# A change to a kernel

A Trainium2 kernel in Tile for eight cores. Each change is traced through the code before it is run; then its result is given, and at the end why.

## The inputs

From the reference program:

~~~python
D_MODEL = 1024
BATCH = 1
SEQ = 2048
DEPTH = 1
D_MIX = D_MODEL
D_CONV = D_MIX // 2
CONV_HEADS = 8
CONV_WIDTH = 3
D_POOL = D_MIX - D_CONV
POOL_WINDOWS = (2, 4, 8, 16)
N_POOL_GROUPS = len(POOL_WINDOWS)
D_POOL_GROUP = D_POOL // N_POOL_GROUPS
D_IN_PROJ = 3 * D_CONV + D_POOL
N_EXPERT_GROUPS = 4
EXPERTS_PER_GROUP = 8
N_EXPERTS = N_EXPERT_GROUPS * EXPERTS_PER_GROUP
TOP_K = 2
D_EXPERT = D_MODEL // 2
EXPERT_BLOCK = 128
D_PLE = 256
DEEPNORM_ALPHA = (2 * DEPTH) ** 0.25
DEEPNORM_BETA = (8 * DEPTH) ** -0.25
LN_EPS = 1e-5
kernel_name = "hybrid_conv_pool_hmoe_encoder"
_drawn_inputs = setup_float32
def setup_float32(seed: int = 0) -> dict:
    key = jax.random.key(0)
    ks = jax.random.split(key, 32)
    L, D = DEPTH, D_MODEL
    def nrm(k, shape, scale):
        return jax.random.normal(k, shape, jnp.float32) * scale
    return {
        "x": nrm(ks[0], (BATCH, SEQ, D), 1.0),
        "p": nrm(ks[1], (DEPTH, BATCH, SEQ, D_PLE), 1.0),
        "ln0_g": 1.0 + nrm(ks[2], (D,), 0.02),
        "ln0_b": nrm(ks[3], (D,), 0.02),
        "w_in": nrm(ks[4], (L, D, D_IN_PROJ), D ** -0.5),
        "b_in": nrm(ks[5], (L, D_IN_PROJ), 0.02),
        "conv_w": nrm(ks[6], (L, CONV_WIDTH, D_CONV), CONV_WIDTH ** -0.5),
        "pool_w": nrm(ks[7], (L, N_POOL_GROUPS, D_POOL_GROUP, D_POOL_GROUP), D_POOL_GROUP ** -0.5),
        "pool_scale": 1.0 + nrm(ks[8], (L, D_POOL), 0.02),
        "w_o": nrm(ks[9], (L, D_MIX, D), DEEPNORM_BETA * D_MIX ** -0.5),
        "ln1_g": 1.0 + nrm(ks[10], (L, D), 0.02),
        "ln1_b": nrm(ks[11], (L, D), 0.02),
        "w_router_group": nrm(ks[12], (L, D, N_EXPERT_GROUPS), D ** -0.5),
        "b_router_group": nrm(ks[13], (L, N_EXPERT_GROUPS), 0.01),
        "w_router_expert": nrm(ks[14], (L, N_EXPERT_GROUPS, D, EXPERTS_PER_GROUP), D ** -0.5),
        "b_router_expert": nrm(ks[15], (L, N_EXPERT_GROUPS, EXPERTS_PER_GROUP), 0.01),
        "w1": nrm(ks[16], (L, N_EXPERTS, D, D_EXPERT), D ** -0.5),
        "w3": nrm(ks[17], (L, N_EXPERTS, D, D_EXPERT), D ** -0.5),
        "w2": nrm(ks[18], (L, N_EXPERTS, D_EXPERT, D), DEEPNORM_BETA * D_EXPERT ** -0.5),
        "w_ple_gate": nrm(ks[19], (L, D, D), D ** -0.5),
        "b_ple_gate": nrm(ks[20], (L, D), 0.02),
        "w_ple_proj": nrm(ks[21], (L, D_PLE, D), DEEPNORM_BETA * D_PLE ** -0.5),
        "ln2_g": 1.0 + nrm(ks[22], (L, D), 0.02),
        "ln2_b": nrm(ks[23], (L, D), 0.02),
    }
def setup_float32(seed=0):
    import zlib
    import numpy as np
    out = dict(_drawn_inputs(seed))
    spreads = {}
    factors = {'b_in': 14.907,
     'pool_scale': 16.711,
     'b_router_group': 26.774,
     'b_router_expert': 21.541,
     'b_ple_gate': 29.364,
     'ln2_g': 22.755,
     'ln2_b': 23.357,
     'ln0_b': 4.147}
    for name, (base, spread) in spreads.items():
        noise = np.random.default_rng([zlib.crc32(name.encode()), seed]).standard_normal(out[name].shape)
        drawn = base * np.exp(spread * noise) if base else spread * noise
        out[name] = __import__('jax').numpy.asarray(drawn.astype(out[name].dtype))
    for name, factor in factors.items():
        out[name] = (out[name] * factor).astype(out[name].dtype)
    return out
def setup_inputs():
    return {k: jnp.asarray(v).astype(jnp.bfloat16) for k, v in setup_float32(0).items()}
~~~

## The kernel

This version passes the check below.

~~~python
import numpy as np
import concourse.bass as bass
import concourse.tile as tile
from concourse import mybir
from concourse.kernels.custom_comms.mesh import tile_mesh_allgather_device, tile_mesh_alltoall_device
F32 = mybir.dt.float32
BF = mybir.dt.bfloat16
I32 = mybir.dt.int32
U32 = mybir.dt.uint32
F16 = mybir.dt.float16
OP = mybir.AluOpType
ACT = mybir.ActivationFunctionType
AX = mybir.AxisListType
ALPHA = float(2 ** 0.25)
EPS = 1e-5
RG = [list(range(8))]
WINDOWS = (2, 4, 8, 16)
def input_shard_spec():
    return {"p": (None, None, ("core_a", "core_b", "hbm"), None)}
def _tables():
    t = np.arange(128)
    cols = {}
    parts = []
    off = 0
    def put(name, a):
        nonlocal off
        a = np.asarray(a, np.float32)
        parts.append(a)
        cols[name] = (off, off + a.shape[1])
        off += a.shape[1]
    put("ident", np.eye(128))
    put("ltri", (t[:, None] < t[None, :]).astype(np.float32))
    put("iota", np.broadcast_to(np.arange(128), (128, 128)))
    put("vals", t[:, None] + np.arange(8)[None, :] * 128 + 1)
    put("rmask", np.broadcast_to((np.arange(32) % 8 != 0), (128, 32)))
    sel = np.zeros((8, 32, 4), np.float32)
    for c in range(8):
        for g in range(4):
            sel[c, g * 8 + c, g] = 1.0
    core = np.zeros((8, 4 * 16 + 2), np.float32)
    for c in range(8):
        pos = c * 256 + np.concatenate([np.arange(8), np.arange(248, 256)])
        for g, w in enumerate(WINDOWS):
            left = w // 2
            right = w - 1 - left
            cnt = np.minimum(pos + right + 1, 2048) - np.maximum(pos - left, 0)
            core[c, 0:32].reshape(4, 8)[g] = (w / cnt.astype(np.float32))[:8]
            core[c, 32:64].reshape(4, 8)[g] = (w / cnt.astype(np.float32))[8:]
        core[c, 64] = 0.0 if c == 0 else 1.0
        core[c, 65] = 0.0 if c == 7 else 1.0
    return np.concatenate(parts, axis=1).astype(np.float32), cols, core, sel
def kernel(tc, ins, outs):
    nc = tc.nc
    V, S, G, T = nc.vector, nc.scalar, nc.gpsimd, nc.tensor
    out = outs[0]
    pid = nc.partition_id()
    tab, cols, core, sel = _tables()
    tab_d = nc.inline_tensor(tab, name="tab")
    core_d = nc.inline_tensor(core, name="coretab")
    sel_d = nc.inline_tensor(sel, name="seltab")
    import contextlib
    es = contextlib.ExitStack()
    with es:
        cp = es.enter_context(tc.tile_pool(name="const", bufs=1))
        wp = es.enter_context(tc.tile_pool(name="wts", bufs=12))
        xr = es.enter_context(tc.tile_pool(name="xr", bufs=1))
        sb = es.enter_context(tc.tile_pool(name="sb", bufs=2))
        sm = es.enter_context(tc.tile_pool(name="small", bufs=2))
        dp = es.enter_context(tc.tile_pool(name="dram", bufs=1, space=bass.MemoryType.DRAM))
        pp = es.enter_context(tc.tile_pool(name="psum", bufs=8, space=bass.MemoryType.PSUM))
        def bank(shape, dt, name):
            return pp.tile(shape, dt, name=name, tag="b")
        x = ins["x"]
        xt = [cp.tile([128, 1024], BF, name=f"x{h}", tag="xs", bufs=2) for h in range(2)]
        xh = sb.tile([128, 1024], BF, name="xh", tag="t2", bufs=3)
        ct = cp.tile([128, tab.shape[1]], F32, name="ct")
        x0d = nc.sync.dma_start(out=xt[0][:], in_=x[0, bass.ds(pid * 256, 128), :])
        nc.scalar.dma_start(out=xh[0:8, :], in_=x[0, bass.ds((pid * 256 + 2040) % 2048, 8), :])
        nc.scalar.dma_start(out=xh[8:16, :], in_=x[0, bass.ds((pid * 256 + 256) % 2048, 8), :])
        x1d = nc.sync.dma_start(out=xt[1][:], in_=x[0, bass.ds(pid * 256 + 128, 128), :])
        nc.sync.dma_start(out=ct[:], in_=tab_d[:, :])
        def C(name):
            a, b = cols[name]
            return ct[:, a:b]
        stg = cp.tile([48, 128], BF, name="stg")
        r0 = 0
        for src in (ins["ln0_g"][:], ins["ln0_b"][:], ins["b_in"][0, :], ins["pool_scale"][0, :]):
            n_ = src.shape[0] // 128
            (nc.sync if r0 < 16 else nc.scalar).dma_start(out=stg[r0:r0 + n_, :], in_=src.rearrange("(k p) -> k p", p=128))
            r0 += n_
        nc.scalar.dma_start(out=stg[36:48, :], in_=ins["conv_w"][0].rearrange("j (c p) -> (j c) p", p=128))
        fv = cp.tile([128, 48], F32, name="fv")
        g0T, b0T, binT, pscT = fv[:, 0:8], fv[:, 8:16], fv[:, 16:32], fv[:, 32:36]
        cwf = fv[:, 36:48].rearrange("p (j c) -> p j c", c=4)
        def rowvec(name, src, n=1024, eng=G, **kw):
            t_ = cp.tile([128, n], BF, name=name, **kw)
            eng.dma_start(out=t_[:], in_=src.unsqueeze(0).broadcast_to([128, n]))
            return t_
        paced = [x0d, x1d]
        def w_dma(dst, src):
            i = nc.sync.dma_start(out=dst, in_=src)
            if len(paced) >= 2:
                tc.add_manual_dep(i.ins, paced[-2].ins.name, mybir.DependencyInfo(mybir.DependencyClass.Sync, mybir.DependencyReason.DATA), reason="pace weights")
            paced.append(i)
        def load_w(src, name):
            t_ = wp.tile([128, 4096], BF, name=name, tag="w")
            w_dma(t_[:].rearrange("p (a n) -> p a n", n=src.shape[-1]), src)
            return t_
        win = {}
        for u in (3, 0, 2, 1):
            win[u] = load_w(ins["w_in"][0, :, u * 512:(u + 1) * 512].rearrange("(k p) n -> p k n", p=128), f"win{u}")
        crt = cp.tile([128, 66], F32, name="crt")
        G.dma_start(out=crt[:], in_=core_d[bass.ds(pid, 1), :].broadcast_to([128, 66]))
        pw = cp.tile([128, 4, 128], BF, name="pw")
        G.dma_start(out=pw[:], in_=ins["pool_w"][0].rearrange("g c d -> c g d"))
        wo = [load_w(ins["w_o"][0, u * 512:(u + 1) * 512, :].rearrange("(k p) n -> p k n", p=128), f"wo{u}") for u in range(2)]
        g0R = rowvec("g0R", ins["ln0_g"][:], tag="gb", bufs=2)
        b0R = rowvec("b0R", ins["ln0_b"][:], tag="gb", bufs=2)
        g1R = rowvec("g1R", ins["ln1_g"][0, :], eng=nc.sync)
        b1R = rowvec("b1R", ins["ln1_b"][0, :], eng=nc.sync)
        wrb = cp.tile([128, 8, 36], BF, name="wrb")
        nc.sync.dma_start(out=wrb[:, :, 0:4], in_=ins["w_router_group"][0].rearrange("(k p) g -> p k g", p=128), allow_slow_non_contiguous=True)
        for g in range(4):
            nc.sync.dma_start(out=wrb[:, :, 4 + g * 8:12 + g * 8], in_=ins["w_router_expert"][0, g].rearrange("(k p) e -> p k e", p=128), allow_slow_non_contiguous=True)
        wr = cp.tile([128, 8, 36], F32, name="wr")
        G.tensor_copy(out=wr[:], in_=wrb[:])
        brb = cp.tile([128, 36], BF, name="brb")
        nc.sync.dma_start(out=brb[:, 0:4], in_=ins["b_router_group"][0:1, :].broadcast_to([128, 4]))
        nc.sync.dma_start(out=brb[:, 4:36], in_=ins["b_router_expert"][0].rearrange("g e -> (g e)").unsqueeze(0).broadcast_to([128, 32]))
        br = cp.tile([128, 36], F32, name="br")
        G.tensor_copy(out=br[:], in_=brb[:])
        bgr = cp.tile([1, 1024], BF, name="bgr")
        nc.sync.dma_start(out=bgr[:], in_=ins["b_ple_gate"][0:1, :])
        wpg = [load_w(ins["w_ple_gate"][0, u * 512:(u + 1) * 512, :].rearrange("(k p) n -> p k n", p=128), f"wpg{u}") for u in range(2)]
        wppt = wp.tile([128, 4096], BF, name="wpp", tag="w")
        wpp = wppt[:, 0:2048].rearrange("p (k n) -> p k n", n=1024)
        w_dma(wpp, ins["w_ple_proj"][0].rearrange("(k p) n -> p k n", p=128))
        pt = cp.tile([128, 2, 256], BF, name="pt")
        nc.sync.dma_start(out=pt[:], in_=ins["p"][0, 0].rearrange("(h p) c -> p h c", p=128))
        self_ = cp.tile([32, 4], F32, name="self")
        G.dma_start(out=self_[:], in_=sel_d[bass.ds(pid, 1), :, :].rearrange("o e g -> (o e) g"))
        selb = cp.tile([32, 4], BF, name="selb")
        G.tensor_copy(out=selb[:], in_=self_[:])
        XD = [dp.tile([1024, 1024], BF, name=f"X{h}") for h in range(2)]
        ew = []
        for g in range(4):
            e = pid + g * 8
            w1 = load_w(ins["w1"][0, bass.ds(e, 1), :, :].rearrange("o (k p) n -> p (o k) n", p=128), f"w1_{g}")
            w3 = load_w(ins["w3"][0, bass.ds(e, 1), :, :].rearrange("o (k p) n -> p (o k) n", p=128), f"w3_{g}")
            w2 = load_w(ins["w2"][0, bass.ds(e, 1), :, :].rearrange("o (k p) n -> p (o k) n", p=128), f"w2_{g}")
            ew.append((w1[:].rearrange("p (k n) -> p k n", n=512), w3[:].rearrange("p (k n) -> p k n", n=512), w2[:].rearrange("p (k n) -> p k n", n=1024)))
        g2R = rowvec("g2R", ins["ln2_g"][0, :], eng=nc.sync)
        b2R = rowvec("b2R", ins["ln2_b"][0, :], eng=nc.sync)
        identb = cp.tile([128, 128], BF, name="identb")
        S.copy(out=identb[:], in_=C("ident"))
        ltrib = cp.tile([128, 128], BF, name="ltrib")
        G.tensor_copy(out=ltrib[:], in_=C("ltri"))
        onesb = cp.tile([128, 128], BF, name="onesb")
        G.memset(onesb[:], 1.0)
        def ln_mv(src, mv, n=128):
            st = sm.tile([128, 2, 6], F32, name="st")
            for i in range(2):
                V.bn_stats(out=st[:n, i, :], in_=src[:n, i * 512:(i + 1) * 512])
            V.bn_aggr(out=mv, in_=st[:n, :, :])
        def rsqrt(var, n):
            ve = sm.tile([128, 2, n], F32, name="ve")
            V.tensor_scalar(out=ve[:, 0, :], in0=var, scalar1=EPS, scalar2=None, op0=OP.add)
            it = sm.tile([128, n], I32, name="it")
            V.tensor_scalar(out=it[:], in0=ve[:, 0, :].bitcast(I32), scalar1=1, scalar2=None, op0=OP.logical_shift_right)
            rs = sm.tile([128, n], F32, name="rs")
            V.tensor_scalar(out=rs[:].bitcast(I32), in0=it[:], scalar1=-1.0, scalar2=float(0x5F3759DF), op0=OP.mult, op1=OP.add)
            V.tensor_scalar(out=ve[:, 1, :], in0=ve[:, 0, :], scalar1=-0.5, scalar2=None, op0=OP.mult)
            nt = sm.tile([128, n], F32, name="nt")
            for _ in range(3):
                if n == 1:
                    V.tensor_scalar(out=nt[:], in0=rs[:], scalar1=rs[:, 0:1], scalar2=ve[:, 1, 0:1], op0=OP.mult, op1=OP.mult)
                else:
                    V.tensor_tensor(out=nt[:], in0=rs[:], in1=rs[:], op=OP.mult)
                    V.tensor_tensor(out=nt[:], in0=nt[:], in1=ve[:, 1, :], op=OP.mult)
                V.scalar_tensor_tensor(out=rs[:], in0=nt[:], scalar=1.5, in1=rs[:], op0=OP.add, op1=OP.mult)
            return rs
        x0Tt = xr.tile([128, 4096], BF, name="x0T", tag="sB")
        x0T = x0Tt[:, 0:2176].rearrange("p (k n) -> p k n", n=272)
        mv3 = cp.tile([128, 3, 2], F32, name="mv3")
        V.memset(mv3[:], 1.0)
        for i, (src, n) in enumerate(((xt[0], 128), (xh, 16), (xt[1], 128))):
            ln_mv(src, mv3[:n, i, :], n)
        rs3 = rsqrt(mv3[:, :, 1], 3)
        fp_ = bank([128, 48], BF, "fp_")
        T.transpose(fp_[:], stg[:], identb[:48, :48])
        V.tensor_copy(out=fv[:], in_=fp_[:])
        nb = sm.tile([128, 1], F32, name="nb")
        V.scalar_tensor_tensor(out=nb[:], in0=mv3[:, 2, 0:1], scalar=-1.0, in1=rs3[:, 2:3], op0=OP.mult, op1=OP.mult)
        for i, (src, n) in enumerate(((xt[0], 128), (xh, 16), (xt[1], 128))):
            xn = sb.tile([128, 1024], BF, name="xn", tag="t2", bufs=3)
            if i == 2:
                S.activation(out=xn[:], in_=src[:], func=ACT.Identity, bias=nb[:, 0:1], scale=rs3[:, 2:3])
            else:
                V.tensor_scalar(out=xn[:n, :], in0=src[:n, :], scalar1=mv3[:n, i, 0:1], scalar2=rs3[:n, i:i + 1], op0=OP.subtract, op1=OP.mult)
            for q in range(2):
                tp = bank([128, 4, 128], BF, "tp")
                for k in range(4):
                    T.transpose(tp[:, k, :n], xn[:n, (4 * q + k) * 128:(4 * q + k + 1) * 128], identb[:n, :n])
                for k in range(4):
                    kk = 4 * q + k
                    if i == 1:
                        dst = x0T[:, kk, :].rearrange("p (a b) -> p a b", b=8)[:, 0:34:33, :]
                        sr = tp[:, k, 0:16].rearrange("p (a b) -> p a b", b=8)
                    else:
                        dst = x0T[:, kk, 8 + i * 64:136 + i * 64]
                        sr = tp[:, k, :]
                    if q == 0:
                        S.activation(out=dst, in_=sr, func=ACT.Identity, bias=b0T[:, kk:kk + 1], scale=g0T[:, kk:kk + 1])
                    else:
                        V.tensor_scalar(out=dst, in0=sr, scalar1=g0T[:, kk:kk + 1], scalar2=b0T[:, kk:kk + 1], op0=OP.mult, op1=OP.add)
        ax0 = []
        def resid(h):
            i = 2 * h
            a = cp.tile([128, 1024], F32, name=f"ax0_{h}")
            V.scalar_tensor_tensor(out=a[:], in0=xt[h][:], scalar=mv3[:, i, 0:1], in1=g0R[:], op0=OP.subtract, op1=OP.mult)
            V.scalar_tensor_tensor(out=a[:], in0=a[:], scalar=rs3[:, i:i + 1], in1=b0R[:], op0=OP.mult, op1=OP.add)
            ax0.append(a)
        yTt = xr.tile([128, 8192], BF, name="yT", tag="sA")
        yT = yTt[:, 0:2048].rearrange("p (h k n) -> p h k n", h=2, k=8)
        def zmm(dst, u, c, xs):
            w = win[u][:].rearrange("p (k n) -> p k n", n=512)
            for k in range(8):
                T.matmul(dst, lhsT=w[:, k, c * 128:(c + 1) * 128], rhs=xs[:, k, :], start=(k == 0), stop=(k == 7))
        def mixer(h):
            xs = x0T[:, :, h * 128:h * 128 + 144]
            msk = crt[:, 64 + h:65 + h]
            e0 = 0 if h == 0 else 136
            u4 = sb.tile([128, 4, 144], F32, name="u4", bufs=1)
            for q in range(2):
                up = bank([128, 2, 144], F32, "up")
                for c in range(2):
                    zmm(up[:, c, :], 3, 2 * q + c, xs)
                for c in range(2):
                    S.activation(out=u4[:, 2 * q + c, :], in_=up[:, c, :], func=ACT.Identity, bias=binT[:, 12 + 2 * q + c:13 + 2 * q + c], scale=1.0)
            V.tensor_scalar(out=u4[:, :, e0:e0 + 8], in0=u4[:, :, e0:e0 + 8], scalar1=msk, scalar2=None, op0=OP.mult)
            hh = sb.tile([128, 4, 144], F32, name="hh", bufs=1)
            v = sb.tile([128, 4, 144], F32, name="v", bufs=1)
            y = sb.tile([128, 4, 128], F32, name="y", bufs=1)
            for c in range(4):
                    p_ = bank([128, 3, 144], F32, "pz")
                    for j, u in ((0, 0), (1, 2), (2, 1)):
                        zmm(p_[:, j, :], u, c, xs)
                    S.activation(out=hh[:, c, :], in_=p_[:, 0, :], func=ACT.Identity, bias=binT[:, c:c + 1], scale=1.0)
                    V.scalar_tensor_tensor(out=v[:, c, :], in0=p_[:, 1, :], scalar=binT[:, 8 + c:9 + c], in1=hh[:, c, :], op0=OP.add, op1=OP.mult)
                    V.tensor_scalar(out=v[:, c, e0:e0 + 8], in0=v[:, c, e0:e0 + 8], scalar1=msk, scalar2=None, op0=OP.mult)
                    S.activation(out=y[:, c, :], in_=v[:, c, 7:135], func=ACT.Copy, scale=cwf[:, 0, c:c + 1])
                    V.scalar_tensor_tensor(out=y[:, c, :], in0=v[:, c, 8:136], scalar=cwf[:, 1, c:c + 1], in1=y[:, c, :], op0=OP.mult, op1=OP.add)
                    V.scalar_tensor_tensor(out=y[:, c, :], in0=v[:, c, 9:137], scalar=cwf[:, 2, c:c + 1], in1=y[:, c, :], op0=OP.mult, op1=OP.add)
                    V.scalar_tensor_tensor(out=yT[:, h, c, :], in0=p_[:, 2, 8:136], scalar=binT[:, 4 + c:5 + c], in1=y[:, c, :], op0=OP.add, op1=OP.mult)
            cur, n = u4, 144
            pd = sb.tile([128, 4, 128], BF, name="pd", bufs=1)
            zp = bank([128, 4, 128], F32, "zp")
            te = 0 if h == 0 else 120
            for c, w in enumerate(WINDOWS):
                st_ = w // 2
                n2 = n - st_
                nx = sb.tile([128, 4 - c, n2], F32, name=f"s{w}", bufs=1)
                src = cur[:, :, :] if c == 0 else cur[:, 1:, :]
                V.tensor_tensor(out=nx[:], in0=src[:, :, :n2], in1=src[:, :, st_:st_ + n2], op=OP.add)
                cur, n = nx, n2
                of = 8 - w // 2
                er = crt[:, h * 32 + c * 8:h * 32 + c * 8 + 8]
                V.tensor_tensor(out=nx[:, 0, of + te:of + te + 8], in0=nx[:, 0, of + te:of + te + 8], in1=er, op=OP.mult)
                V.scalar_tensor_tensor(out=pd[:, c, :], in0=nx[:, 0, of:of + 128], scalar=1.0 / w, in1=u4[:, c, 8:136], op0=OP.mult, op1=OP.subtract)
                T.matmul(zp[:, c, :], lhsT=pw[:, c, :], rhs=pd[:, c, :], start=True, stop=True)
            V.tensor_tensor(out=yT[:, h, 4:8, :], in0=zp[:], in1=pscT.unsqueeze(2).broadcast_to([128, 4, 128]), op=OP.mult)
        base = []
        gate8 = []
        mall = []
        x1Tb = []
        for h in range(2):
            mixer(h)
            resid(h)
            t1 = ax0[h]
            for n in range(2):
                mx = bank([128, 512], F32, "mx")
                for k in range(8):
                    w = wo[k // 4][:].rearrange("p (k n) -> p k n", n=1024)
                    T.matmul(mx[:], lhsT=yT[:, h, k, :], rhs=w[:, k % 4, n * 512:(n + 1) * 512], start=(k == 0), stop=(k == 7))
                V.scalar_tensor_tensor(out=t1[:, n * 512:(n + 1) * 512], in0=ax0[h][:, n * 512:(n + 1) * 512], scalar=ALPHA, in1=mx[:], op0=OP.mult, op1=OP.add)
            mv = sm.tile([128, 2], F32, name="mv")
            ln_mv(t1, mv[:])
            rs = rsqrt(mv[:, 1:2], 1)
            x1 = t1
            V.scalar_tensor_tensor(out=x1[:], in0=t1[:], scalar=mv[:, 0:1], in1=g1R[:], op0=OP.subtract, op1=OP.mult)
            V.scalar_tensor_tensor(out=x1[:], in0=x1[:], scalar=rs[:, 0:1], in1=b1R[:], op0=OP.mult, op1=OP.add)
            sd = cp.tile([128, 1024], BF, name=f"send{h}", tag="xs", bufs=2)
            S.copy(out=sd[:], in_=x1[:])
            tile_mesh_allgather_device(tc, XD[h][:, :].rearrange("(r p) f -> r p f", p=128), sd[:], "R p f -> S R p f", replica_groups=RG, stream=f"x{h}")
            base.append(x1)
            x1f = sb.tile([128, 8, 128], F32, name="x1f", tag="f4", bufs=1)
            xb = cp.tile([128, 8, 128], BF, name=f"x1T{h}")
            for q in range(2):
                tp = bank([128, 4, 128], F32, "tp1")
                for k in range(4):
                    T.transpose(tp[:, k, :], x1[:, (4 * q + k) * 128:(4 * q + k + 1) * 128], C("ident"))
                if q == 0:
                    S.copy(out=x1f[:, 0:4, :], in_=tp[:])
                    S.copy(out=xb[:, 0:4, :], in_=tp[:])
                else:
                    V.tensor_copy(out=x1f[:, 4:8, :], in_=tp[:])
                    V.tensor_copy(out=xb[:, 4:8, :], in_=tp[:])
            lg = bank([128, 36], F32, "lg")
            for k in range(8):
                T.matmul(lg[:], lhsT=x1f[:, k, :], rhs=wr[:, k, :], start=(k == 0), stop=(k == 7))
            L = sm.tile([128, 44], F32, name="L")
            V.memset(L[:, 36:44], -1e30)
            V.tensor_tensor(out=L[:, 0:36], in0=lg[:], in1=br[:], op=OP.add)
            gp = sm.tile([128, 8], F32, name="gp")
            V.memset(gp[:, 4:8], -1e30)
            V.tensor_copy(out=gp[:, 0:4], in_=L[:, 0:4])
            g8 = sm.tile([128, 8], F32, name="g8")
            V.max(out=g8[:], in_=gp[:])
            gi = sm.tile([128, 8], U32, name="gi")
            V.max_index(out=gi[:], in_max=g8[:], in_values=gp[:])
            gif = sm.tile([128, 1], F32, name="gif")
            V.tensor_copy(out=gif[:], in_=gi[:, 0:1])
            th = sm.tile([128, 4], F32, name="th")
            V.tensor_scalar(out=th[:], in0=L[:, 0:4], scalar1=g8[:, 0:1], scalar2=0.5, op0=OP.subtract, op1=OP.mult)
            S.activation(out=th[:], in_=th[:], func=ACT.Tanh)
            den = sm.tile([128, 4], F32, name="den")
            V.tensor_scalar(out=den[:], in0=th[:], scalar1=-1.0, scalar2=1.0, op0=OP.mult, op1=OP.add)
            V.reciprocal(out=den[:], in_=den[:])
            V.scalar_tensor_tensor(out=den[:], in0=th[:], scalar=1.0, in1=den[:], op0=OP.add, op1=OP.mult)
            gw = sm.tile([128, 1], F32, name="gw")
            V.tensor_reduce(out=gw[:], in_=den[:], axis=AX.X, op=OP.add)
            V.reciprocal(out=gw[:], in_=gw[:])
            pen = sm.tile([128, 4], F32, name="pen")
            V.tensor_scalar(out=pen[:], in0=C("iota")[:, 0:4], scalar1=gif[:, 0:1], scalar2=None, op0=OP.is_equal)
            V.tensor_scalar(out=pen[:], in0=pen[:], scalar1=1e30, scalar2=-1e30, op0=OP.mult, op1=OP.add)
            me = sm.tile([128, 32], F32, name="me")
            V.tensor_tensor(out=me[:].rearrange("p (g e) -> p g e", e=8), in0=L[:, 4:36].rearrange("p (g e) -> p g e", e=8), in1=pen[:].unsqueeze(2).broadcast_to([128, 4, 8]), op=OP.add)
            e8 = sm.tile([128, 8], F32, name="e8")
            V.max(out=e8[:], in_=me[:])
            ei = sm.tile([128, 8], U32, name="ei")
            V.max_index(out=ei[:], in_max=e8[:], in_values=me[:])
            eif = sm.tile([128, 2], F32, name="eif")
            V.tensor_copy(out=eif[:], in_=ei[:, 0:2])
            oh = sm.tile([128, 2, 32], F32, name="oh")
            for j in range(2):
                V.tensor_scalar(out=oh[:, j, :], in0=C("iota")[:, 0:32], scalar1=eif[:, j:j + 1], scalar2=None, op0=OP.is_equal)
            msk = sm.tile([128, 32], BF, name="msk")
            V.tensor_tensor(out=msk[:], in0=oh[:, 0, :], in1=oh[:, 1, :], op=OP.add)
            mt = bank([32, 128], BF, "mt")
            T.transpose(mt[:], msk[:], identb[:])
            ms = cp.tile([32, 128], BF, name=f"ms{h}")
            V.tensor_copy(out=ms[:], in_=mt[:])
            ma = cp.tile([32, 8, 128], BF, name=f"mall{h}")
            tile_mesh_allgather_device(tc, ma[:], ms[:], "R p f -> S p R f", replica_groups=RG, stream=f"m{h}")
            x1Tb.append(xb)
            mall.append(ma)
            dd = sm.tile([128, 1], F32, name="dd")
            V.tensor_tensor(out=dd[:], in0=e8[:, 0:1], in1=e8[:, 1:2], op=OP.subtract)
            S.activation(out=dd[:], in_=dd[:], func=ACT.Tanh, scale=0.5)
            ww = sm.tile([128, 2], F32, name="ww")
            V.tensor_scalar(out=ww[:, 0:1], in0=dd[:], scalar1=0.5, scalar2=0.5, op0=OP.mult, op1=OP.add)
            V.tensor_scalar(out=ww[:, 1:2], in0=dd[:], scalar1=-0.5, scalar2=0.5, op0=OP.mult, op1=OP.add)
            V.tensor_scalar(out=ww[:], in0=ww[:], scalar1=gw[:, 0:1], scalar2=None, op0=OP.mult)
            gg = sm.tile([128, 32], F32, name="gg")
            V.tensor_scalar(out=gg[:], in0=oh[:, 0, :], scalar1=ww[:, 0:1], scalar2=None, op0=OP.mult)
            V.scalar_tensor_tensor(out=gg[:], in0=oh[:, 1, :], scalar=ww[:, 1:2], in1=gg[:], op0=OP.mult, op1=OP.add)
            g8c = cp.tile([128, 8], F32, name=f"g8c{h}")
            V.tensor_reduce(out=g8c[:], in_=gg[:].rearrange("p (g c) -> p c g", c=8), axis=AX.X, op=OP.add)
            gate8.append(g8c)
        pT = cp.tile([128, 2, 256], BF, name="pT")
        for h in range(2):
            tp = bank([128, 2, 128], BF, "tpp")
            for k in range(2):
                T.transpose(tp[:, k, :], pt[:, h, k * 128:(k + 1) * 128], identb[:])
            S.copy(out=pT[:, :, h * 128:(h + 1) * 128], in_=tp[:])
        for h in range(2):
            sg = sb.tile([128, 1024], F32, name="sg", tag="f4", bufs=1)
            for n in range(2):
                ns = slice(n * 512, (n + 1) * 512)
                gt = bank([128, 512], F32, "gt")
                pj = bank([128, 512], F32, "pj")
                for k in range(8):
                    w = wpg[k // 4][:].rearrange("p (k n) -> p k n", n=1024)
                    T.matmul(gt[:], lhsT=x1Tb[h][:, k, :], rhs=w[:, k % 4, ns], start=(k == 0), stop=False)
                T.matmul(gt[:], lhsT=onesb[0:1, :], rhs=bgr[0:1, ns], start=False, stop=True)
                for k in range(2):
                    T.matmul(pj[:], lhsT=pT[:, k, h * 128:(h + 1) * 128], rhs=wpp[:, k, ns], start=(k == 0), stop=(k == 1))
                S.activation(out=sg[:, ns], in_=gt[:], func=ACT.Tanh, scale=0.5)
                G.tensor_scalar(out=sg[:, ns], in0=sg[:, ns], scalar1=0.5, scalar2=0.5, op0=OP.mult, op1=OP.add)
                V.tensor_tensor(out=sg[:, ns], in0=sg[:, ns], in1=pj[:], op=OP.mult)
            V.scalar_tensor_tensor(out=base[h][:], in0=base[h][:], scalar=ALPHA, in1=sg[:], op0=OP.mult, op1=OP.add)
        for h in range(2):
            mp = bank([128, 8, 4], F32, "mp")
            for r in range(8):
                T.matmul(mp[:, r, :], lhsT=mall[h][:, r, :], rhs=selb[:], start=True, stop=True)
            M = sm.tile([128, 32], F32, name="M")
            V.tensor_copy(out=M[:].rearrange("p (g r) -> p r g", g=4), in_=mp[:])
            Mb = sm.tile([128, 32], BF, name="Mb")
            V.tensor_copy(out=Mb[:], in_=M[:])
            inc = sm.tile([128, 32], F32, name="inc")
            V.tensor_tensor_scan(out=inc[:], data0=C("rmask"), data1=M[:], initial=0.0, op0=OP.mult, op1=OP.add)
            exc = sm.tile([128, 32], BF, name="exc")
            V.tensor_tensor(out=exc[:], in0=inc[:], in1=M[:], op=OP.subtract)
            rk = bank([128, 32], F32, "rk")
            T.matmul(rk[:], lhsT=ltrib[:], rhs=Mb[:], start=True, stop=False)
            T.matmul(rk[:], lhsT=onesb[:], rhs=exc[:], start=False, stop=True)
            mr = sm.tile([128, 32], F32, name="mr")
            V.tensor_tensor(out=mr[:], in0=M[:], in1=rk[:], op=OP.mult)
            rv = sm.tile([128, 8], F32, name="rv")
            V.tensor_reduce(out=rv[:], in_=mr[:].rearrange("p (g r) -> p r g", g=4), axis=AX.X, op=OP.add)
            B = sm.tile([128, 8, 4], F16, name="B")
            V.tensor_tensor(out=B[:], in0=M[:].rearrange("p (g r) -> p r g", g=4), in1=C("vals").unsqueeze(2).broadcast_to([128, 8, 4]), op=OP.mult)
            A = sb.tile([128, 8, 128], F16, name="A", tag="ad", bufs=1)
            V.tensor_tensor(out=A[:], in0=rv[:].unsqueeze(2).broadcast_to([128, 8, 128]), in1=C("iota").unsqueeze(1).broadcast_to([128, 8, 128]), op=OP.is_equal)
            ip = bank([128, 4], F32, "ip")
            for r in range(8):
                T.matmul(ip[:], lhsT=A[:, r, :], rhs=B[:, r, :], start=(r == 0), stop=(r == 7))
            idx = sm.tile([128, 4], I32, name="idx")
            V.tensor_scalar(out=idx[:], in0=ip[:], scalar1=-1.0, scalar2=None, op0=OP.add)
            xgt = xr.tile([128, 8192 if h == 0 else 4096], BF, name=f"xg{h}", tag=("sA", "sB")[h])
            xg = xgt[:, 0:4096].rearrange("p (g n) -> p g n", n=1024)
            G.memset(xg, 0.0)
            for g in range(4):
                G.indirect_dma_start(out=xg[:, g, :], out_offset=None, in_=XD[h][:, :], in_offset=bass.IndirectOffsetOnAxis(ap=idx[:, g:g + 1].bitcast(U32), axis=0), bounds_check=1023, oob_is_err=False)
            for g in range(4):
                w1, w3, w2 = ew[g]
                xT = sb.tile([128, 8, 128], BF, name="xT", tag="t2", bufs=3)
                for q in range(2):
                    xp = bank([128, 4, 128], BF, "xp")
                    for k in range(4):
                        T.transpose(xp[:, k, :], xg[:, g, (4 * q + k) * 128:(4 * q + k + 1) * 128], identb[:])
                    if q == 0:
                        S.copy(out=xT[:, 0:4, :], in_=xp[:])
                    else:
                        V.tensor_copy(out=xT[:, 4:8, :], in_=xp[:])
                hp = [bank([128, 4, 128], F32, "hp") for _ in range(2)]
                for j, w in ((0, w1), (1, w3)):
                    for m in range(4):
                        for k in range(8):
                            T.matmul(hp[j][:, m, :], lhsT=w[:, k, m * 128:(m + 1) * 128], rhs=xT[:, k, :], start=(k == 0), stop=(k == 7))
                sl = sb.tile([128, 512], F32, name="sl")
                S.activation(out=sl[:], in_=hp[0][:].rearrange("p m n -> p (m n)"), func=ACT.Silu)
                hT = sb.tile([128, 4, 128], BF, name="hT")
                V.tensor_tensor(out=hT[:].rearrange("p m n -> p (m n)"), in0=sl[:], in1=hp[1][:].rearrange("p m n -> p (m n)"), op=OP.mult)
                ys = sb.tile([128, 1024], BF, name="ys", tag="ys", bufs=3)
                for n in range(2):
                    yp = bank([128, 512], F32, "yp")
                    for m in range(4):
                        T.matmul(yp[:], lhsT=hT[:, m, :], rhs=w2[:, m, n * 512:(n + 1) * 512], start=(m == 0), stop=(m == 3))
                    if n == 0:
                        S.copy(out=ys[:, 0:512], in_=yp[:])
                    else:
                        V.tensor_copy(out=ys[:, 512:1024], in_=yp[:])
                G.indirect_dma_start(out=XD[h][:, :], out_offset=bass.IndirectOffsetOnAxis(ap=idx[:, g:g + 1].bitcast(U32), axis=0), in_=ys[:], in_offset=None, bounds_check=1023, oob_is_err=False)
        for h in range(2):
            rct = xr.tile([128, 8192], BF, name="recv", tag="sA")
            rc = rct[:].rearrange("p (r f) -> p r f", f=1024)
            tile_mesh_alltoall_device(tc, rc, XD[h][:, :], "R (S t) f -> S t R f", sizes={"t": 128}, replica_groups=RG, stream=f"r{h}")
            dg = sb.tile([128, 8, 128], BF, name="dg", tag="ad", bufs=1)
            for c in range(8):
                V.tensor_scalar(out=dg[:, c, :], in0=identb[:], scalar1=gate8[h][:, c:c + 1], scalar2=None, op0=OP.mult)
            t2 = base[h]
            for n in range(2):
                fp = bank([128, 512], F32, "fp")
                for c in range(8):
                    T.matmul(fp[:], lhsT=dg[:, c, :], rhs=rc[:, c, n * 512:(n + 1) * 512], start=(c == 0), stop=(c == 7))
                V.tensor_tensor(out=t2[:, n * 512:(n + 1) * 512], in0=t2[:, n * 512:(n + 1) * 512], in1=fp[:], op=OP.add)
            mv = sm.tile([128, 2], F32, name="mv")
            ln_mv(t2, mv[:])
            rs = rsqrt(mv[:, 1:2], 1)
            V.tensor_scalar(out=t2[:], in0=t2[:], scalar1=mv[:, 0:1], scalar2=rs[:, 0:1], op0=OP.subtract, op1=OP.mult)
            V.tensor_tensor(out=t2[:], in0=t2[:], in1=g2R[:], op=OP.mult)
            ot = sb.tile([128, 1024], BF, name="ot", tag="ys", bufs=3)
            V.tensor_tensor(out=ot[:], in0=t2[:], in1=b2R[:], op=OP.add)
            oa = dp.tile([1024, 1024], BF, name=f"oall{h}")
            tile_mesh_allgather_device(tc, oa[:, :].rearrange("(r p) f -> r p f", p=128), ot[:], "R p f -> S R p f", replica_groups=RG, stream=f"o{h}")
            nc.sync.dma_start(out=out[0].rearrange("(r b t) f -> r b t f", r=8, b=2)[:, h, :, :], in_=oa[:, :].rearrange("(r t) f -> r t f", t=128))
~~~

## The check

Each version is built for the chip and then run in the instruction-level simulator with its race detector on. The run must end, and the outputs must be finite and agree with the reference within bounds. A version can fail by a data race, a semaphore race, a deadlock, NaN or inf, wrong values, a read of memory that it has not written, or a refusal by the build. The simulator fills memory that was never written with NaN and refuses most reads of bytes that still belong to an earlier tile. Tile gives a tile its slot at its first write; tiles of one tag take their slots in the order in which the code first writes them, while other ready work may be reordered; a deadlock over slots is found when the kernel is built.

## Change 1, to the kernel above

~~~diff
--- before.py
+++ after.py
@@ -269,13 +269,97 @@
                 V.scalar_tensor_tensor(out=pd[:, c, :], in0=nx[:, 0, of:of + 128], scalar=1.0 / w, in1=u4[:, c, 8:136], op0=OP.mult, op1=OP.subtract)
                 T.matmul(zp[:, c, :], lhsT=pw[:, c, :], rhs=pd[:, c, :], start=True, stop=True)
             V.tensor_tensor(out=yT[:, h, 4:8, :], in0=zp[:], in1=pscT.unsqueeze(2).broadcast_to([128, 4, 128]), op=OP.mult)
+        def route(h):
+            mp = bank([128, 8, 4], F32, "mp")
+            for r in range(8):
+                T.matmul(mp[:, r, :], lhsT=mall[h][:, r, :], rhs=selb[:], start=True, stop=True)
+            M = sm.tile([128, 32], F32, name="M")
+            V.tensor_copy(out=M[:].rearrange("p (g r) -> p r g", g=4), in_=mp[:])
+            Mb = sm.tile([128, 32], BF, name="Mb")
+            V.tensor_copy(out=Mb[:], in_=M[:])
+            inc = sm.tile([128, 32], F32, name="inc")
+            V.tensor_tensor_scan(out=inc[:], data0=C("rmask"), data1=M[:], initial=0.0, op0=OP.mult, op1=OP.add)
+            exc = sm.tile([128, 32], BF, name="exc")
+            V.tensor_tensor(out=exc[:], in0=inc[:], in1=M[:], op=OP.subtract)
+            rk = bank([128, 32], F32, "rk")
+            T.matmul(rk[:], lhsT=ltrib[:], rhs=Mb[:], start=True, stop=False)
+            T.matmul(rk[:], lhsT=onesb[:], rhs=exc[:], start=False, stop=True)
+            mr = sm.tile([128, 32], F32, name="mr")
+            V.tensor_tensor(out=mr[:], in0=M[:], in1=rk[:], op=OP.mult)
+            rv = sm.tile([128, 8], F32, name="rv")
+            V.tensor_reduce(out=rv[:], in_=mr[:].rearrange("p (g r) -> p r g", g=4), axis=AX.X, op=OP.add)
+            B = sm.tile([128, 8, 4], F16, name="B")
+            V.tensor_tensor(out=B[:], in0=M[:].rearrange("p (g r) -> p r g", g=4), in1=C("vals").unsqueeze(2).broadcast_to([128, 8, 4]), op=OP.mult)
+            A = sb.tile([128, 8, 128], F16, name="A", tag="ad", bufs=1)
+            V.tensor_tensor(out=A[:], in0=rv[:].unsqueeze(2).broadcast_to([128, 8, 128]), in1=C("iota").unsqueeze(1).broadcast_to([128, 8, 128]), op=OP.is_equal)
+            ip = bank([128, 4], F32, "ip")
+            for r in range(8):
+                T.matmul(ip[:], lhsT=A[:, r, :], rhs=B[:, r, :], start=(r == 0), stop=(r == 7))
+            idx = cp.tile([128, 4], I32, name=f"idx{h}")
+            V.tensor_scalar(out=idx[:], in0=ip[:], scalar1=-1.0, scalar2=None, op0=OP.add)
+            xgt = xr.tile([128, 8192 if h == 0 else 4096], BF, name=f"xg{h}", tag=("sA", "sB")[h])
+            xg = xgt[:, 0:4096].rearrange("p (g n) -> p g n", n=1024)
+            G.memset(xg, 0.0)
+            for g in range(4):
+                G.indirect_dma_start(out=xg[:, g, :], out_offset=None, in_=XD[h][:, :], in_offset=bass.IndirectOffsetOnAxis(ap=idx[:, g:g + 1].bitcast(U32), axis=0), bounds_check=1023, oob_is_err=False)
+            return xg, idx
+        def experts(h, xg, idx):
+            for g in range(4):
+                w1, w3, w2 = ew[g]
+                xT = sb.tile([128, 8, 128], BF, name="xT", tag="t2", bufs=3)
+                for q in range(2):
+                    xp = bank([128, 4, 128], BF, "xp")
+                    for k in range(4):
+                        T.transpose(xp[:, k, :], xg[:, g, (4 * q + k) * 128:(4 * q + k + 1) * 128], identb[:])
+                    if q == 0:
+                        S.copy(out=xT[:, 0:4, :], in_=xp[:])
+                    else:
+                        V.tensor_copy(out=xT[:, 4:8, :], in_=xp[:])
+                hp = [bank([128, 4, 128], F32, "hp") for _ in range(2)]
+                for j, w in ((0, w1), (1, w3)):
+                    for m in range(4):
+                        for k in range(8):
+                            T.matmul(hp[j][:, m, :], lhsT=w[:, k, m * 128:(m + 1) * 128], rhs=xT[:, k, :], start=(k == 0), stop=(k == 7))
+                sl = sb.tile([128, 512], F32, name="sl")
+                S.activation(out=sl[:], in_=hp[0][:].rearrange("p m n -> p (m n)"), func=ACT.Silu)
+                hT = sb.tile([128, 4, 128], BF, name="hT")
+                V.tensor_tensor(out=hT[:].rearrange("p m n -> p (m n)"), in0=sl[:], in1=hp[1][:].rearrange("p m n -> p (m n)"), op=OP.mult)
+                ys = sb.tile([128, 1024], BF, name="ys", tag="ys", bufs=3)
+                for n in range(2):
+                    yp = bank([128, 512], F32, "yp")
+                    for m in range(4):
+                        T.matmul(yp[:], lhsT=hT[:, m, :], rhs=w2[:, m, n * 512:(n + 1) * 512], start=(m == 0), stop=(m == 3))
+                    if n == 0:
+                        S.copy(out=ys[:, 0:512], in_=yp[:])
+                    else:
+                        V.tensor_copy(out=ys[:, 512:1024], in_=yp[:])
+                G.indirect_dma_start(out=XD[h][:, :], out_offset=bass.IndirectOffsetOnAxis(ap=idx[:, g:g + 1].bitcast(U32), axis=0), in_=ys[:], in_offset=None, bounds_check=1023, oob_is_err=False)
+        def ple(h):
+            sg = sb.tile([128, 1024], F32, name="sg", tag="f4", bufs=1)
+            for n in range(2):
+                ns = slice(n * 512, (n + 1) * 512)
+                gt = bank([128, 512], F32, "gt")
+                pj = bank([128, 512], F32, "pj")
+                for k in range(8):
+                    w = wpg[k // 4][:].rearrange("p (k n) -> p k n", n=1024)
+                    T.matmul(gt[:], lhsT=x1Tb[h][:, k, :], rhs=w[:, k % 4, ns], start=(k == 0), stop=False)
+                T.matmul(gt[:], lhsT=onesb[0:1, :], rhs=bgr[0:1, ns], start=False, stop=True)
+                for k in range(2):
+                    T.matmul(pj[:], lhsT=pT[:, k, h * 128:(h + 1) * 128], rhs=wpp[:, k, ns], start=(k == 0), stop=(k == 1))
+                S.activation(out=sg[:, ns], in_=gt[:], func=ACT.Tanh, scale=0.5)
+                G.tensor_scalar(out=sg[:, ns], in0=sg[:, ns], scalar1=0.5, scalar2=0.5, op0=OP.mult, op1=OP.add)
+                V.tensor_tensor(out=sg[:, ns], in0=sg[:, ns], in1=pj[:], op=OP.mult)
+            V.scalar_tensor_tensor(out=base[h][:], in0=base[h][:], scalar=ALPHA, in1=sg[:], op0=OP.mult, op1=OP.add)
         base = []
         gate8 = []
+        routed = []
         mall = []
         x1Tb = []
         for h in range(2):
             mixer(h)
             resid(h)
+            if h == 1:
+                routed.append(route(0))
             t1 = ax0[h]
             for n in range(2):
                 mx = bank([128, 512], F32, "mx")
@@ -373,85 +457,11 @@
             for k in range(2):
                 T.transpose(tp[:, k, :], pt[:, h, k * 128:(k + 1) * 128], identb[:])
             S.copy(out=pT[:, :, h * 128:(h + 1) * 128], in_=tp[:])
-        for h in range(2):
-            sg = sb.tile([128, 1024], F32, name="sg", tag="f4", bufs=1)
-            for n in range(2):
-                ns = slice(n * 512, (n + 1) * 512)
-                gt = bank([128, 512], F32, "gt")
-                pj = bank([128, 512], F32, "pj")
-                for k in range(8):
-                    w = wpg[k // 4][:].rearrange("p (k n) -> p k n", n=1024)
-                    T.matmul(gt[:], lhsT=x1Tb[h][:, k, :], rhs=w[:, k % 4, ns], start=(k == 0), stop=False)
-                T.matmul(gt[:], lhsT=onesb[0:1, :], rhs=bgr[0:1, ns], start=False, stop=True)
-                for k in range(2):
-                    T.matmul(pj[:], lhsT=pT[:, k, h * 128:(h + 1) * 128], rhs=wpp[:, k, ns], start=(k == 0), stop=(k == 1))
-                S.activation(out=sg[:, ns], in_=gt[:], func=ACT.Tanh, scale=0.5)
-                G.tensor_scalar(out=sg[:, ns], in0=sg[:, ns], scalar1=0.5, scalar2=0.5, op0=OP.mult, op1=OP.add)
-                V.tensor_tensor(out=sg[:, ns], in0=sg[:, ns], in1=pj[:], op=OP.mult)
-            V.scalar_tensor_tensor(out=base[h][:], in0=base[h][:], scalar=ALPHA, in1=sg[:], op0=OP.mult, op1=OP.add)
-        for h in range(2):
-            mp = bank([128, 8, 4], F32, "mp")
-            for r in range(8):
-                T.matmul(mp[:, r, :], lhsT=mall[h][:, r, :], rhs=selb[:], start=True, stop=True)
-            M = sm.tile([128, 32], F32, name="M")
-            V.tensor_copy(out=M[:].rearrange("p (g r) -> p r g", g=4), in_=mp[:])
-            Mb = sm.tile([128, 32], BF, name="Mb")
-            V.tensor_copy(out=Mb[:], in_=M[:])
-            inc = sm.tile([128, 32], F32, name="inc")
-            V.tensor_tensor_scan(out=inc[:], data0=C("rmask"), data1=M[:], initial=0.0, op0=OP.mult, op1=OP.add)
-            exc = sm.tile([128, 32], BF, name="exc")
-            V.tensor_tensor(out=exc[:], in0=inc[:], in1=M[:], op=OP.subtract)
-            rk = bank([128, 32], F32, "rk")
-            T.matmul(rk[:], lhsT=ltrib[:], rhs=Mb[:], start=True, stop=False)
-            T.matmul(rk[:], lhsT=onesb[:], rhs=exc[:], start=False, stop=True)
-            mr = sm.tile([128, 32], F32, name="mr")
-            V.tensor_tensor(out=mr[:], in0=M[:], in1=rk[:], op=OP.mult)
-            rv = sm.tile([128, 8], F32, name="rv")
-            V.tensor_reduce(out=rv[:], in_=mr[:].rearrange("p (g r) -> p r g", g=4), axis=AX.X, op=OP.add)
-            B = sm.tile([128, 8, 4], F16, name="B")
-            V.tensor_tensor(out=B[:], in0=M[:].rearrange("p (g r) -> p r g", g=4), in1=C("vals").unsqueeze(2).broadcast_to([128, 8, 4]), op=OP.mult)
-            A = sb.tile([128, 8, 128], F16, name="A", tag="ad", bufs=1)
-            V.tensor_tensor(out=A[:], in0=rv[:].unsqueeze(2).broadcast_to([128, 8, 128]), in1=C("iota").unsqueeze(1).broadcast_to([128, 8, 128]), op=OP.is_equal)
-            ip = bank([128, 4], F32, "ip")
-            for r in range(8):
-                T.matmul(ip[:], lhsT=A[:, r, :], rhs=B[:, r, :], start=(r == 0), stop=(r == 7))
-            idx = sm.tile([128, 4], I32, name="idx")
-            V.tensor_scalar(out=idx[:], in0=ip[:], scalar1=-1.0, scalar2=None, op0=OP.add)
-            xgt = xr.tile([128, 8192 if h == 0 else 4096], BF, name=f"xg{h}", tag=("sA", "sB")[h])
-            xg = xgt[:, 0:4096].rearrange("p (g n) -> p g n", n=1024)
-            G.memset(xg, 0.0)
-            for g in range(4):
-                G.indirect_dma_start(out=xg[:, g, :], out_offset=None, in_=XD[h][:, :], in_offset=bass.IndirectOffsetOnAxis(ap=idx[:, g:g + 1].bitcast(U32), axis=0), bounds_check=1023, oob_is_err=False)
-            for g in range(4):
-                w1, w3, w2 = ew[g]
-                xT = sb.tile([128, 8, 128], BF, name="xT", tag="t2", bufs=3)
-                for q in range(2):
-                    xp = bank([128, 4, 128], BF, "xp")
-                    for k in range(4):
-                        T.transpose(xp[:, k, :], xg[:, g, (4 * q + k) * 128:(4 * q + k + 1) * 128], identb[:])
-                    if q == 0:
-                        S.copy(out=xT[:, 0:4, :], in_=xp[:])
-                    else:
-                        V.tensor_copy(out=xT[:, 4:8, :], in_=xp[:])
-                hp = [bank([128, 4, 128], F32, "hp") for _ in range(2)]
-                for j, w in ((0, w1), (1, w3)):
-                    for m in range(4):
-                        for k in range(8):
-                            T.matmul(hp[j][:, m, :], lhsT=w[:, k, m * 128:(m + 1) * 128], rhs=xT[:, k, :], start=(k == 0), stop=(k == 7))
-                sl = sb.tile([128, 512], F32, name="sl")
-                S.activation(out=sl[:], in_=hp[0][:].rearrange("p m n -> p (m n)"), func=ACT.Silu)
-                hT = sb.tile([128, 4, 128], BF, name="hT")
-                V.tensor_tensor(out=hT[:].rearrange("p m n -> p (m n)"), in0=sl[:], in1=hp[1][:].rearrange("p m n -> p (m n)"), op=OP.mult)
-                ys = sb.tile([128, 1024], BF, name="ys", tag="ys", bufs=3)
-                for n in range(2):
-                    yp = bank([128, 512], F32, "yp")
-                    for m in range(4):
-                        T.matmul(yp[:], lhsT=hT[:, m, :], rhs=w2[:, m, n * 512:(n + 1) * 512], start=(m == 0), stop=(m == 3))
-                    if n == 0:
-                        S.copy(out=ys[:, 0:512], in_=yp[:])
-                    else:
-                        V.tensor_copy(out=ys[:, 512:1024], in_=yp[:])
-                G.indirect_dma_start(out=XD[h][:, :], out_offset=bass.IndirectOffsetOnAxis(ap=idx[:, g:g + 1].bitcast(U32), axis=0), in_=ys[:], in_offset=None, bounds_check=1023, oob_is_err=False)
+        ple(0)
+        ple(1)
+        routed.append(route(1))
+        experts(0, *routed[0])
+        experts(1, *routed[1])
         for h in range(2):
             rct = xr.tile([128, 8192], BF, name="recv", tag="sA")
             rc = rct[:].rearrange("p (r f) -> p r f", f=1024)
~~~

### Trace

**Step 1. The diff, hunk by hunk.**
- Hunk 1a adds `route(h)`: banks `mp`, `rk`, `ip` of tag "b"; `sm` tiles `M` to `B`; `A` of tag "ad"; `idx` moved from `sm` to `cp` as `idx{h}`; `xg{h}` of tag "sA" or "sB"; four gathers from `XD[h]`.
- Hunk 1b adds `experts(h, xg, idx)`: tags "t2", "sl", "hT", "ys", banks `xp`, `hp`, `yp`, and scatters into `XD[h]`.
- Hunk 1c adds `ple(h)`: `sg` of tag "f4", banks `gt` and `pj`, an update of `base[h]`.
- Hunk 1d adds `routed` and calls `route(0)` at h == 1, after `mixer(1)` and `resid(1)`.
- Hunk 2 replaces the two loops by `ple(0)`, `ple(1)`, `route(1)`, `experts(0, ...)`, `experts(1, ...)`.

**Step 2. Names and first writers.** `route(0)` reads `mall[0]`, which `mall.append(ma)` filled in trip h = 0. It reads `selb`, `ltrib`, `onesb` and `C(...)`, all written before the mixers. `ple` reads `pT`, a closure variable assigned before `ple(0)` is called. `routed` is bound before the loop; it holds the pair for half 0 at index 0 and the pair for half 1 at index 1, matching the calls. `gate8` is used only in the tail. No name is read before its writer.

**Step 3. Tag "sA", one buffer.** First writes in code order are `yT` (trip 0), `xg0` at `G.memset(xg, 0.0)`, `recv` for half 0, then `recv` for half 1. The new placement puts the memset ahead, in code, of the h = 1 projection `T.matmul(mx[:], lhsT=yT[:, h, k, :], ...)`. Does the memset overwrite `yT[:, 1]`, or does it deadlock? The tile's release depends on every accessor of `yT`, those 16 matmuls included, so the memset waits for them. That rules out an overwrite, provided later-coded accessors count. The weights show that they do: tag "w" has 12 buffers and 21 tiles (4 + 2 + 2 + 1 + 12). The 13th, `w1_1`, is loaded in code before any `mixer` reads `win3`, whose slot it takes. The same pattern is thus already in use.

**Step 4. Is there a cycle through that wait?** The memset needs the 16 `mx` matmuls. They need `yT[:, 1]` (Vector, in `mixer(1)`), `wo`, and banks. `yT[:, 1]` needs `x0T`, `win`, `pw` and `crt`, none of which comes from `xg0`. `wo` tiles are among the first 12 weights and need no slot to come free. Nothing between `route(0)` and `mx` reads `xg0`; its first reader is the transpose in `experts(0)`. The memset and the gathers may be held on GpSimd while TensorE and VectorE go on. GpSimd work needed by `mx` at h = 1 is only the early `pw` and `crt` DMAs and const setup. If the scheduler places the memset early in the GpSimd stream, what stands behind it waits only on local TensorE progress. No cycle.

**Step 5. PSUM, tag "b", 8 banks.** The order at h = 1 is ..., `zp`, `mp`, `rk`, `ip`, `mx`, `mx`, `tp1`, ... `mp` is freed by the copy into `M`, `rk` by the product into `mr`, `ip` by the write of `idx`. None needs `xg0`. `mp` waits for `mall[0]`, and `mx` at h = 1 follows it in slot order. Can that gather among cores depend on a peer's h = 1 work? Stream `m0` sends `ms0`, made from trip 0 alone, on every core. A late `m0` costs time and closes no loop.
Later the order is `gt`/`pj` four times each, then `mp`, `rk`, `ip` of half 1, then the expert banks. `route(1)` waits for `m1`, which no expert feeds.

Accumulation groups: `mp` runs eight closed matmuls, `rk` starts once and closes once, `ip` starts at r = 0 and stops at 7. Each has its own bank, so one group's clearing of bits over its bank and quadrants, as the PSUM page of the Trainium skill describes, cannot reach another tile's partial sum.

**Step 6. Other shared tags.** "ad" with one buffer: `A0`, `A1`, `dg0`, `dg1`. `A0` is freed by `ip` in `route(0)`, `A1` by `ip` in `route(1)`. "f4": `x1f` twice, then `sg` twice, the old order; `x1f` at h = 1 waits only for trip 0's `lg`. "sB": `x0T`, then `xg1`; the mixers are its last readers. "t2": the `xT` tiles follow `xn` as before. "ys": eight `ys` and two `ot`, the order unchanged.
The `sm` tiles of `route` have two buffers and two uses, so none is overwritten.

**Step 7. Life of `idx`.** `idx0` must live from trip 1 to the last scatter of `experts(0)`, across `route(1)`. In `cp` the names are `idx0` and `idx1`, two separate tags with one buffer each. Two tiles of 16 bytes replace a two-buffer tag of the same shape, so space does not grow.

**Step 8. `XD[h]`.** For half 0 the writers and readers in order are allgather `x0`, four gathers, four scatters, alltoall `r0`. For half 1 they are the same with `x1` and `r1`. The gathers now sit earlier, while stream `x1` runs. Can `x1` touch gathered bytes? It writes `XD[1]`, another DRAM tile. Scatters of half 0 come after all its gathers in code and write the tile they read, so a dependency orders them. The DMA page of the Trainium skill warns that one queue alone does not order dependent DMAs; Tile generates the waits from the tracked accesses. The bodies of the mesh helpers are not printed; their call order `x0, m0, x1, m1, r0, o0, r1, o1` does not move.

**Step 9. Values and operand rules.** Statements in the three functions are those of the removed loops. GpSimd touches only SBUF (`sg`, `xg`) and DMA. Does the memset still precede the gathers, whose out-of-range rows are skipped? Both write `xg`, memset first, so unused rows stay 0 and `idx` of -1 viewed as U32 fails the bound as before. `ple(h)` updates `base[h]` after `x1` has been sent and transposed; those reads stand earlier in code. The tail reads `base[h]` afterwards.

**Step 10. Weighing.** No fault was followed to an end. The riskiest new access is `G.memset(xg, 0.0)` into the slot of `yT` ahead in code of the h = 1 projection. The release after all accessors closes it, and the 12-buffer weight pool already relies on that rule. What is left is a possible build deadlock over that slot, for which no closing edge was found. The forecast is that the version should pass.

Verdict before the run: it passes the check (chance of passing: 88 in 100).

### Result

The version passed the check.

## Why change 1 passed

A near version deadlocked:

~~~text
concourse.bass_interp.DeadlockException: Deadlock detected!
Tile w1_3_208 (needed by I-209, InstDMACopy from kernel.py::101) is waiting for a slot of tag 'w' of pool 'wts' (bufs=12); all of that tag's slots are held by w1_0_190, w1_1_196, w1_2_202, w2_0_194, w2_1_200, w2_2_206, w3_0_192, w3_1_198, w3_2_204, wpg0_176, wpg1_178, wpp_180.
Tile dg_2042 (needed by I-2043, InstTensorScalarPtr from kernel.py::469) is waiting for a slot of tag 'ad' of pool 'sb' (bufs=1); all of that tag's slots are held by dg_1973.
[cut]
~~~

From that version to this one:

~~~diff
--- before.py
+++ after.py
@@ -359,4 +359,6 @@
             mixer(h)
             resid(h)
+            if h == 1:
+                routed.append(route(0))
             t1 = ax0[h]
             for n in range(2):
@@ -450,6 +452,4 @@
             V.tensor_reduce(out=g8c[:], in_=gg[:].rearrange("p (g c) -> p c g", c=8), axis=AX.X, op=OP.add)
             gate8.append(g8c)
-            routed.append(route(h))
-        experts(0, *routed[0])
         pT = cp.tile([128, 2, 256], BF, name="pT")
         for h in range(2):
@@ -459,6 +459,8 @@
             S.copy(out=pT[:, :, h * 128:(h + 1) * 128], in_=tp[:])
         ple(0)
+        ple(1)
+        routed.append(route(1))
+        experts(0, *routed[0])
         experts(1, *routed[1])
-        ple(1)
         for h in range(2):
             rct = xr.tile([128, 8192], BF, name="recv", tag="sA")
~~~

The place that could most easily break is tag "w": 12 slots, 21 tiles. The first 12 are four `win`, two `wo`, `wpg0`, `wpg1`, `wpp` and `w1_0`, `w3_0`, `w2_0`. The six tiles of groups 1 and 2 replace `win` and `wo`. The three of group 3 then need the slots of `wpg0`, `wpg1` and `wpp`, last read by `ple(1)`; groups 0 to 2 stay held until `experts(1)`.

Here `ple(0)` and `ple(1)` both precede `experts(0, *routed[0])`, and read nothing from the experts, so those three slots come free before group 3 is used.

The near version called `experts(0, ...)` before `ple(0)`, and `ple(1)` after `experts(1, ...)`. Its message shows `w1_3_208` waiting with exactly those three and the nine tiles of groups 0 to 2 as holders. `experts(0)` needs `w1_3`; `w1_3` needs a slot that only later-coded work, `ple(1)` or `experts(1)`, frees. `ple` cannot overtake, because its `gt` and `pj` banks share tag "b" with the expert banks, which stand earlier in code, and tiles of one tag are first written in code order. The wait of `dg_2042` is likely downstream.

Of the two deciding rules, code order within a tag is stated with the check. That a slot comes free only after its tile's last reader is not stated there; the holders in the message agree with it.

On a chip. No chip run of this version is shown, and a pass in the simulator leaves that open.

The trace in hindsight. Steps 3 to 5 decided the forecast, by following the slot of `yT` and the banks. The counts hold: 4 + 2 + 2 + 1 + 12 = 21 weights, the 13th is `w1_1`, and `gt`/`pj` come four times each.

The main gap is in the closing of risks. Step 6 goes through the other shared tags without "w", and step 3 uses that tag only as a precedent. Nothing follows group 3 to the release of `wpg0`, `wpg1` and `wpp`.

Step 9, "Statements in the three functions are those of the removed loops": one differs, `idx` now comes from `cp`, as step 7 itself records.

Step 4, "what stands behind it waits only on local TensorE progress", is too narrow. The memset waits for `mx` at h = 1, whose bank follows `mp`, and `mp` waits for the peers' `m0`, as step 5 says. Its "only the early `pw` and `crt` DMAs and const setup" also leaves out `g0R` and `b0R`, loaded from GpSimd and needed through the earlier `tp1` banks. Neither closes a cycle, since `m0`, `g0R` and `b0R` need nothing from `xg0`.

Step 8 rested partly on unprinted mesh helpers. The pass settles the doubt in step 10 over "sA" at build; no second fault was named.

To carry over. When a change reorders phases that read tiles of one rotating tag, list the tiles beyond its buffer count and check that the last reader of each slot's old tile can run before the first reader of the new one.
